# A change to a kernel

A Trainium2 kernel in Tile. Each change is traced through the code before it is run; then its result is given, and at the end why.

## The reference

~~~python
import numpy as np
def setup_inputs():
    batch, seq, dim = 16, 512, 1024
    num_loras = 8
    return {
        "x": np.random.randn(batch, seq, dim).astype(np.float32),
        "router_weights": np.random.randn(dim, num_loras).astype(np.float32),
    }
def reference(x: np.ndarray, router_weights: np.ndarray) -> np.ndarray:
    logits = np.matmul(x, router_weights)
    exp_logits = np.exp(logits - np.max(logits, axis=-1, keepdims=True))
    return (exp_logits / np.sum(exp_logits, axis=-1, keepdims=True)).astype(np.float32)
import numpy as _np_drawn
_drawn = setup_inputs
def setup_inputs():
    _np_drawn.random.seed(160462276)
    return _drawn()
~~~

## The kernel

This version passes the check below.

~~~python
from contextlib import ExitStack
import concourse.bass as bass
import concourse.tile as tile
from concourse import bass_utils, mybir
from concourse.masks import make_identity
from concourse._compat import with_exitstack
@with_exitstack
def kernel_body(
    ctx: ExitStack,
    tc: tile.TileContext,
    x: bass.AP,
    router_weights: bass.AP,
    out: bass.AP,
):
    nc = tc.nc
    P = 128
    B, S, D = x.shape
    D2, N = router_weights.shape
    assert D2 == D
    M = B * S
    fp32 = mybir.dt.float32
    bf16 = mybir.dt.bfloat16
    Exp = mybir.ActivationFunctionType.Exp
    X = mybir.AxisListType.X
    ALU = mybir.AluOpType
    Q, L, T = 4, 32, 4
    G = M // (T * P)
    GB = 4
    NB = G // GB
    W = D // 2
    WB = W // L
    KO = D // P
    TAIL_T = T - 1
    assert G * T * P == M and NB * GB == G
    x_v = x.rearrange("b s d -> (b s) d").rearrange("(t p g) d -> t p g d", t=T, p=P)
    out_v = out.rearrange("b s n -> (b s) n").rearrange(
        "(t q l g) n -> t l q g n", t=T, q=Q, l=L
    )
    out_tail = out.rearrange("b s n -> (b s) n").rearrange("(t p g) n -> t p g n", t=T, p=P)
    const = ctx.enter_context(tc.tile_pool(name="const", bufs=1))
    xpool = ctx.enter_context(tc.tile_pool(name="x", bufs=9))
    xtail = ctx.enter_context(tc.tile_pool(name="xtail", bufs=1))
    tpool = ctx.enter_context(tc.tile_pool(name="xt", bufs=2))
    xtp = ctx.enter_context(tc.tile_pool(name="xT", bufs=2))
    sm = ctx.enter_context(tc.tile_pool(name="sm", bufs=2))
    ps_lt = ctx.enter_context(tc.tile_pool(name="ps_lt", bufs=2, space=bass.MemoryType.PSUM))
    ps_out = ctx.enter_context(tc.tile_pool(name="ps_out", bufs=2, space=bass.MemoryType.PSUM))
    ps_t = ctx.enter_context(tc.tile_pool(name="ps_t", bufs=2, space=bass.MemoryType.PSUM))
    ps_lg = ctx.enter_context(tc.tile_pool(name="ps_lg", bufs=1, space=bass.MemoryType.PSUM))
    LAST = NB - 1
    TAIL_LOADS = [2, 1, 1]
    with tc.manual_schedule():
        xs = {}
        tail = []
        ident_bf = const.tile([P, P], bf16)
        ident = const.tile([P, P], fp32)
        for nb in range(NB):
            for t in range(T):
                if nb == LAST and t == TAIL_T:
                    g = nb * GB
                    for i, r in enumerate(TAIL_LOADS):
                        xb = xtail.tile([P, r, D], bf16, name=f"xl{i}", tag=f"xl{i}")
                        nc.gpsimd.dma_start(out=xb[:], in_=x_v[t, :, g:g + r, :])
                        tail += [(xb, k) for k in range(r)]
                        g += r
                    continue
                xb = xpool.tile([P, GB, D], bf16, name="xb")
                if nb == 0 and t == 0:
                    for k in range(GB):
                        nc.gpsimd.dma_start(out=xb[:, k, :], in_=x_v[t, :, k, :])
                else:
                    nc.gpsimd.dma_start(out=xb[:], in_=x_v[t, :, nb * GB:(nb + 1) * GB, :])
                xs[nb, t] = xb
                if nb == 0 and t == 0:
                    make_identity(nc, ident)
        w_blk = const.tile([P, WB, 2 * N], fp32)
        w_nat = const.tile([P, KO, N], fp32)
        wv = router_weights.rearrange("(b i two) n -> i b (two n)", i=L, two=2)
        for q in range(Q):
            nc.sync.dma_start(out=w_blk[q * L:(q + 1) * L], in_=wv)
        nc.sync.dma_start(
            out=w_nat[:], in_=router_weights.rearrange("(ko ki) n -> ki ko n", ki=P)
        )
        wd = const.tile([P, WB, 2, Q * N], bf16)
        nc.vector.memset(wd[:], 0.0)
        for q in range(Q):
            nc.vector.tensor_copy(
                out=wd[q * L:(q + 1) * L, :, :, q * N:(q + 1) * N],
                in_=w_blk[q * L:(q + 1) * L].rearrange("p b (two n) -> p b two n", two=2),
            )
        w_bf = const.tile([P, KO, N], bf16)
        nc.vector.tensor_copy(out=w_bf[:], in_=w_nat[:])
        nc.vector.tensor_copy(out=ident_bf[:], in_=ident[:])
        fold = const.tile([P, Q * N], fp32)
        nc.vector.reduce_sum(
            fold[:], ident[:].rearrange("p (c j) -> p j c", c=Q), axis=X
        )
        outv = const.tile([P, Q, G, N], fp32)
        out_t = const.tile([P, GB, N], fp32)
        def softmax(lg, rows, dst, np_):
            shape = [np_] + rows
            ax = X
            mx = sm.tile([P] + rows + [1], fp32, name="mx")
            nc.vector.reduce_max(mx[:np_, ..., 0], lg, axis=ax)
            ex = sm.tile([P] + rows + [N], fp32, name="ex")
            nc.vector.tensor_tensor(
                out=ex[:np_], in0=lg, in1=mx[:np_].broadcast_to(shape + [N]), op=ALU.subtract
            )
            ev = sm.tile([P] + rows + [N], fp32, name="ev")
            nc.scalar.activation(ev[:np_], ex[:np_], func=Exp)
            ssum = sm.tile([P] + rows + [1], fp32, name="ssum")
            nc.vector.reduce_sum(ssum[:np_, ..., 0], ev[:np_], axis=ax)
            inv = sm.tile([P] + rows + [1], fp32, name="inv")
            nc.vector.reciprocal(inv[:np_], ssum[:np_])
            nc.vector.tensor_tensor(
                out=dst, in0=ev[:np_], in1=inv[:np_].broadcast_to(shape + [N]), op=ALU.mult
            )
        xts = {}
        def turn(nb, t):
            if t == 0:
                xts[nb] = tpool.tile([P, T, GB, W], fp32, name="xt")
            nc.vector.transpose(
                out=xts[nb][:, t].rearrange("p g w -> p (g w)"),
                in_=xs[nb, t][:].rearrange("p g d -> p (g d)").bitcast(fp32),
            )
        def logits(nb, nt):
            lt = ps_lt.tile([P, T, GB, L], fp32, name="lt")
            xv = xts[nb][:].rearrange("p t g w -> p (t g w)").bitcast(bf16).rearrange(
                "p (t g b l two) -> p t g b l two", t=T, g=GB, b=WB, two=2
            )
            steps = 2 * WB
            for s in range(steps):
                b, two = divmod(s, 2)
                c = s % Q
                nc.tensor.matmul(
                    lt[c * L:(c + 1) * L, 0:nt],
                    lhsT=wd[:, b, two, :],
                    rhs=xv[:, 0:nt, :, b, :, two],
                    start=(s < Q),
                    stop=(s >= steps - Q),
                )
            return lt
        def back(nb, nt, lt):
            lts = sm.tile([P, GB, T, L], fp32, name="lts")
            nc.scalar.copy(lts[:, :, 0:nt, :].rearrange("p g t l -> p t g l"), lt[:, 0:nt])
            po = ps_out.tile([P, GB, Q, N], fp32, name="po")
            for g in range(GB):
                nc.tensor.matmul(
                    po[0:nt * L, g].rearrange("p q n -> p (q n)"),
                    lhsT=lts[:, g, 0:nt, :],
                    rhs=fold[:],
                    start=True,
                    stop=True,
                )
            softmax(
                po[0:nt * L],
                [GB, Q],
                outv[0:nt * L, :, nb * GB:(nb + 1) * GB, :].rearrange("p q g n -> p g q n"),
                nt * L,
            )
        def store(g0, g1, t, eng):
            eng.dma_start(
                out=out_v[t, :, :, g0:g1, :], in_=outv[t * L:(t + 1) * L, :, g0:g1, :]
            )
        lt = {}
        for nb in range(NB):
            nt = T if nb < LAST else TAIL_T
            for t in range(nt):
                turn(nb, t)
                if t == 1 and nb > 0:
                    back(nb - 1, T, lt.pop(nb - 1))
            lt[nb] = logits(nb, nt)
        for t in range(T):
            store(0, LAST * GB, t, nc.sync)
        lg = ps_lg.tile([P, GB, N], fp32, name="lg")
        def project(j, xT):
            for ko in range(KO):
                nc.tensor.matmul(
                    lg[:, j, :], lhsT=xT[:, ko, :], rhs=w_bf[:, ko, :],
                    start=(ko == 0), stop=(ko == KO - 1),
                )
        pend = None
        for j, (xb, k) in enumerate(tail):
            pt = ps_t.tile([P, KO, P], bf16, name="pt")
            for ko in range(KO):
                nc.tensor.transpose(pt[:, ko, :], xb[:, k, ko * P:(ko + 1) * P], ident_bf[:])
            xT = xtp.tile([P, KO, P], bf16, name="xT")
            nc.vector.tensor_copy(out=xT[:], in_=pt[:])
            if pend is not None:
                project(*pend)
            if j == 0:
                back(LAST, TAIL_T, lt.pop(LAST))
                for t in range(TAIL_T):
                    store(LAST * GB, G, t, nc.sync)
            pend = (j, xT)
        project(*pend)
        softmax(lg[:], [GB], out_t[:], P)
        nc.scalar.dma_start(out=out_tail[TAIL_T, :, LAST * GB:G, :], in_=out_t[:])
_INS = ['x', 'router_weights']
_OUTS = [((16, 512, 8), 'float32')]
def kernel(**inputs):
    import numpy as _np
    import concourse.bacc as _bacc
    import concourse.tile as _tile
    from concourse import mybir as _mybir
    from concourse.bass_utils import run_bass_kernel_spmd as _run
    nc = _bacc.Bacc("TRN2", target_bir_lowering=False, num_devices=1)
    arrays, args = {}, []
    for name in _INS:
        a = _np.ascontiguousarray(inputs[name])
        if a.dtype.kind in "iu":
            a = a.astype(_np.int64)
        arrays[f"in_{name}_dram"] = a
        args.append(nc.dram_tensor(f"in_{name}_dram", a.shape, _mybir.dt.from_np(a.dtype), kind="ExternalInput").ap())
    for i, (shape, dtype) in enumerate(_OUTS):
        dt = _mybir.dt.from_np(_np.dtype(dtype))
        args.append(nc.dram_tensor(f"out_{i}_dram", shape, dt, kind="ExternalOutput").ap())
    with _tile.TileContext(nc) as tc:
        kernel_body(tc, *args)
    r = _run(nc, [arrays], core_ids=[0])
    got = tuple(r.results[0][f"out_{i}_dram"] for i in range(len(_OUTS)))
    return got[0]
~~~

## The check

Each version is built for the chip and then run in the instruction-level simulator with its race detector on. The run must end, and the outputs must be finite and agree with the reference within bounds. A version can fail by a data race, a semaphore race, a deadlock, NaN or inf, wrong values, a read of memory that it has not written, or a refusal by the build. The simulator fills memory that was never written with NaN and refuses most reads of bytes that still belong to an earlier tile. Tile gives a tile its slot at its first write; tiles of one tag take their slots in the order in which the code first writes them, while other ready work may be reordered; a deadlock over slots is found when the kernel is built.

## Change 1, to the kernel above

~~~diff
--- before.py
+++ after.py
@@ -26,104 +26,141 @@
     Q, L, T = 4, 32, 4
     G = M // (T * P)
     GB = 4
-    NB = G // GB
+    NB = G // GB - 1
     W = D // 2
     WB = W // L
     KO = D // P
-    TAIL_T = T - 1
-    assert G * T * P == M and NB * GB == G
+    assert G * T * P == M and (NB + 1) * GB == G
     x_v = x.rearrange("b s d -> (b s) d").rearrange("(t p g) d -> t p g d", t=T, p=P)
     out_v = out.rearrange("b s n -> (b s) n").rearrange(
         "(t q l g) n -> t l q g n", t=T, q=Q, l=L
     )
-    out_tail = out.rearrange("b s n -> (b s) n").rearrange("(t p g) n -> t p g n", t=T, p=P)
+    out_tail = out.rearrange("b s n -> (b s) n").rearrange("(t p g) n -> p t g n", t=T, p=P)
+    TAIL = [(0, 0, 4), (1, 0, 2), (1, 2, 2), (2, 0, 2), (2, 2, 1), (2, 3, 1)]
+    TAIL += [(3, k, 1) for k in range(GB)]
+    blocks = [(t, k) for t in range(T) for k in range(GB)]
+    NT = len(blocks)
+    GROUPS = [8, 7, 1]
     const = ctx.enter_context(tc.tile_pool(name="const", bufs=1))
-    xpool = ctx.enter_context(tc.tile_pool(name="x", bufs=9))
-    xtail = ctx.enter_context(tc.tile_pool(name="xtail", bufs=1))
+    bpool = ctx.enter_context(tc.tile_pool(name="xb", bufs=6))
+    tail_pool = ctx.enter_context(tc.tile_pool(name="xtail", bufs=1))
     tpool = ctx.enter_context(tc.tile_pool(name="xt", bufs=2))
-    xtp = ctx.enter_context(tc.tile_pool(name="xT", bufs=2))
+    xtp = ctx.enter_context(tc.tile_pool(name="xT", bufs=4))
     sm = ctx.enter_context(tc.tile_pool(name="sm", bufs=2))
-    ps_lt = ctx.enter_context(tc.tile_pool(name="ps_lt", bufs=2, space=bass.MemoryType.PSUM))
-    ps_out = ctx.enter_context(tc.tile_pool(name="ps_out", bufs=2, space=bass.MemoryType.PSUM))
-    ps_t = ctx.enter_context(tc.tile_pool(name="ps_t", bufs=2, space=bass.MemoryType.PSUM))
-    ps_lg = ctx.enter_context(tc.tile_pool(name="ps_lg", bufs=1, space=bass.MemoryType.PSUM))
-    LAST = NB - 1
-    TAIL_LOADS = [2, 1, 1]
+    ps_lt = ctx.enter_context(tc.tile_pool(name="ps_lt", bufs=1, space=bass.MemoryType.PSUM))
+    ps_out = ctx.enter_context(tc.tile_pool(name="ps_out", bufs=1, space=bass.MemoryType.PSUM))
+    ps_t = ctx.enter_context(tc.tile_pool(name="ps_t", bufs=3, space=bass.MemoryType.PSUM))
+    ps_lg = ctx.enter_context(tc.tile_pool(name="ps_lg", bufs=2, space=bass.MemoryType.PSUM))
+    ps_f = ctx.enter_context(tc.tile_pool(name="ps_f", bufs=1, space=bass.MemoryType.PSUM))
     with tc.manual_schedule():
-        xs = {}
-        tail = []
+        xf = const.tile([P, GB, D], fp32)
+        nc.sync.dma_start(out=xf[:], in_=x_v[0, :, 0:GB, :])
+        w16 = const.tile([WB, L, 2 * N], fp32)
+        w8 = const.tile([KO, P, N], fp32)
+        nc.scalar.dma_start(
+            out=w8[:], in_=router_weights.rearrange("(ko ki) n -> ko ki n", ko=KO)
+        )
+        nc.scalar.dma_start(
+            out=w16[:], in_=router_weights.rearrange("(b i two) n -> b i (two n)", b=WB, two=2)
+        )
+        ident = const.tile([P, P], fp32)
         ident_bf = const.tile([P, P], bf16)
-        ident = const.tile([P, P], fp32)
+        filler = const.tile([P, 512], bf16)
+        wd = const.tile([P, WB, 2, Q * N], bf16)
+        xbs = {(0, 0): bpool.tile([P, GB, D], bf16, name="xb")}
+        n_sw = 0
         for nb in range(NB):
             for t in range(T):
-                if nb == LAST and t == TAIL_T:
-                    g = nb * GB
-                    for i, r in enumerate(TAIL_LOADS):
-                        xb = xtail.tile([P, r, D], bf16, name=f"xl{i}", tag=f"xl{i}")
-                        nc.gpsimd.dma_start(out=xb[:], in_=x_v[t, :, g:g + r, :])
-                        tail += [(xb, k) for k in range(r)]
-                        g += r
+                if (nb, t) == (0, 0):
                     continue
-                xb = xpool.tile([P, GB, D], bf16, name="xb")
-                if nb == 0 and t == 0:
-                    for k in range(GB):
-                        nc.gpsimd.dma_start(out=xb[:, k, :], in_=x_v[t, :, k, :])
-                else:
-                    nc.gpsimd.dma_start(out=xb[:], in_=x_v[t, :, nb * GB:(nb + 1) * GB, :])
-                xs[nb, t] = xb
-                if nb == 0 and t == 0:
+                xb = bpool.tile([P, GB, D], bf16, name="xb")
+                nc.gpsimd.dma_start(out=xb[:], in_=x_v[t, :, nb * GB:(nb + 1) * GB, :])
+                xbs[nb, t] = xb
+                n_sw += 1
+                if n_sw == 2:
                     make_identity(nc, ident)
-        w_blk = const.tile([P, WB, 2 * N], fp32)
-        w_nat = const.tile([P, KO, N], fp32)
-        wv = router_weights.rearrange("(b i two) n -> i b (two n)", i=L, two=2)
+                    nc.gpsimd.memset(wd[:], 0.0)
+                    nc.gpsimd.memset(filler[:], 0.5)
+        tail = {}
+        for i, (t, k0, r) in enumerate(TAIL):
+            xb = tail_pool.tile([P, r, D], bf16, name=f"xl{i}", tag=f"xl{i}")
+            g = NB * GB + k0
+            nc.gpsimd.dma_start(out=xb[:], in_=x_v[t, :, g:g + r, :])
+            for k in range(r):
+                tail[t, k0 + k] = xb[:, k, :]
+        nc.scalar.copy(xbs[0, 0][:], xf[:])
+        nc.vector.tensor_copy(out=ident_bf[:], in_=ident[:])
+        lg = ps_lg.tile([P, 8, N], fp32, name="lg")
+        for n in range(N):
+            nc.tensor.transpose(lg[:, n, :], w8[:, :, n], ident[0:KO, 0:KO])
+        w_bf = const.tile([P, KO, N], bf16)
+        nc.vector.tensor_copy(out=w_bf[:], in_=lg[:].rearrange("p n ko -> p ko n"))
+        w16q = const.tile([WB, Q, L, 2 * N], fp32)
         for q in range(Q):
-            nc.sync.dma_start(out=w_blk[q * L:(q + 1) * L], in_=wv)
-        nc.sync.dma_start(
-            out=w_nat[:], in_=router_weights.rearrange("(ko ki) n -> ki ko n", ki=P)
-        )
-        wd = const.tile([P, WB, 2, Q * N], bf16)
-        nc.vector.memset(wd[:], 0.0)
+            nc.vector.tensor_copy(out=w16q[:, q], in_=w16[:])
+        lt = ps_lt.tile([P, T, GB, L], fp32, name="lt")
+        wt = lt[:].rearrange("p t g l -> p (t g l)")[:, 0:2 * N * WB].rearrange(
+            "p (two n b) -> p two n b", two=2, n=N
+        )
+        for two in range(2):
+            for n in range(N):
+                nc.tensor.transpose(
+                    wt[:, two, n, :],
+                    w16q[:, :, :, two * N + n].rearrange("b q i -> b (q i)"),
+                    ident[0:WB, 0:WB],
+                )
         for q in range(Q):
-            nc.vector.tensor_copy(
-                out=wd[q * L:(q + 1) * L, :, :, q * N:(q + 1) * N],
-                in_=w_blk[q * L:(q + 1) * L].rearrange("p b (two n) -> p b two n", two=2),
-            )
-        w_bf = const.tile([P, KO, N], bf16)
-        nc.vector.tensor_copy(out=w_bf[:], in_=w_nat[:])
-        nc.vector.tensor_copy(out=ident_bf[:], in_=ident[:])
+            for two in range(2):
+                nc.vector.tensor_copy(
+                    out=wd[q * L:(q + 1) * L, :, two, q * N:(q + 1) * N],
+                    in_=wt[q * L:(q + 1) * L, two].rearrange("p n b -> p b n"),
+                )
         fold = const.tile([P, Q * N], fp32)
         nc.vector.reduce_sum(
             fold[:], ident[:].rearrange("p (c j) -> p j c", c=Q), axis=X
         )
-        outv = const.tile([P, Q, G, N], fp32)
-        out_t = const.tile([P, GB, N], fp32)
-        def softmax(lg, rows, dst, np_):
-            shape = [np_] + rows
-            ax = X
+        outv = const.tile([P, Q, NB * GB, N], fp32)
+        out_t = const.tile([P, T, GB, N], fp32)
+        spare = ps_f.tile([P, 512], fp32)
+        def fill(n):
+            for _ in range(n):
+                nc.tensor.matmul(
+                    spare[:], lhsT=filler[:, 0:P], rhs=filler[:], start=True, stop=True
+                )
+        def softmax_steps(lg, rows, dst, last=None):
             mx = sm.tile([P] + rows + [1], fp32, name="mx")
-            nc.vector.reduce_max(mx[:np_, ..., 0], lg, axis=ax)
             ex = sm.tile([P] + rows + [N], fp32, name="ex")
-            nc.vector.tensor_tensor(
-                out=ex[:np_], in0=lg, in1=mx[:np_].broadcast_to(shape + [N]), op=ALU.subtract
-            )
             ev = sm.tile([P] + rows + [N], fp32, name="ev")
-            nc.scalar.activation(ev[:np_], ex[:np_], func=Exp)
             ssum = sm.tile([P] + rows + [1], fp32, name="ssum")
-            nc.vector.reduce_sum(ssum[:np_, ..., 0], ev[:np_], axis=ax)
             inv = sm.tile([P] + rows + [1], fp32, name="inv")
-            nc.vector.reciprocal(inv[:np_], ssum[:np_])
-            nc.vector.tensor_tensor(
-                out=dst, in0=ev[:np_], in1=inv[:np_].broadcast_to(shape + [N]), op=ALU.mult
-            )
+            shape = [P] + rows + [N]
+            def peak():
+                nc.vector.reduce_max(mx[..., 0], lg, axis=X)
+            def power():
+                nc.vector.tensor_tensor(
+                    out=ex[:], in0=lg, in1=mx[:].broadcast_to(shape), op=ALU.subtract
+                )
+                nc.scalar.activation(ev[:], ex[:], func=Exp)
+            def total():
+                nc.vector.reduce_sum(ssum[..., 0], ev[:], axis=X)
+            def recip():
+                nc.vector.reciprocal(inv[:], ssum[:])
+            def scale():
+                nc.vector.tensor_tensor(
+                    out=dst, in0=ev[:], in1=inv[:].broadcast_to(shape), op=ALU.mult
+                )
+                if last is not None:
+                    last()
+            return [peak, power, total, recip, scale]
         xts = {}
         def turn(nb, t):
             if t == 0:
                 xts[nb] = tpool.tile([P, T, GB, W], fp32, name="xt")
             nc.vector.transpose(
                 out=xts[nb][:, t].rearrange("p g w -> p (g w)"),
-                in_=xs[nb, t][:].rearrange("p g d -> p (g d)").bitcast(fp32),
+                in_=xbs[nb, t][:].rearrange("p g d -> p (g d)").bitcast(fp32),
             )
-        def logits(nb, nt):
+        def logits(nb):
             lt = ps_lt.tile([P, T, GB, L], fp32, name="lt")
             xv = xts[nb][:].rearrange("p t g w -> p (t g w)").bitcast(bf16).rearrange(
                 "p (t g b l two) -> p t g b l two", t=T, g=GB, b=WB, two=2
@@ -133,69 +170,129 @@
                 b, two = divmod(s, 2)
                 c = s % Q
                 nc.tensor.matmul(
-                    lt[c * L:(c + 1) * L, 0:nt],
+                    lt[c * L:(c + 1) * L],
                     lhsT=wd[:, b, two, :],
-                    rhs=xv[:, 0:nt, :, b, :, two],
+                    rhs=xv[:, :, :, b, :, two],
                     start=(s < Q),
                     stop=(s >= steps - Q),
                 )
             return lt
-        def back(nb, nt, lt):
+        def copy_out(lt):
             lts = sm.tile([P, GB, T, L], fp32, name="lts")
-            nc.scalar.copy(lts[:, :, 0:nt, :].rearrange("p g t l -> p t g l"), lt[:, 0:nt])
+            nc.scalar.copy(lts[:].rearrange("p g t l -> p t g l"), lt[:])
+            return lts
+        def back(nb, lts):
             po = ps_out.tile([P, GB, Q, N], fp32, name="po")
             for g in range(GB):
                 nc.tensor.matmul(
-                    po[0:nt * L, g].rearrange("p q n -> p (q n)"),
-                    lhsT=lts[:, g, 0:nt, :],
+                    po[:, g].rearrange("p q n -> p (q n)"),
+                    lhsT=lts[:, g],
                     rhs=fold[:],
                     start=True,
                     stop=True,
                 )
-            softmax(
-                po[0:nt * L],
-                [GB, Q],
-                outv[0:nt * L, :, nb * GB:(nb + 1) * GB, :].rearrange("p q g n -> p g q n"),
-                nt * L,
+            def stored():
+                if nb == NB - 1:
+                    for t in range(T):
+                        nc.sync.dma_start(
+                            out=out_v[t, :, :, 0:NB * GB, :], in_=outv[t * L:(t + 1) * L]
+                        )
+            return softmax_steps(
+                po[:], [GB, Q],
+                outv[:, :, nb * GB:(nb + 1) * GB, :].rearrange("p q g n -> p g q n"), stored,
             )
-        def store(g0, g1, t, eng):
-            eng.dma_start(
-                out=out_v[t, :, :, g0:g1, :], in_=outv[t * L:(t + 1) * L, :, g0:g1, :]
+        lt = None
+        later = []
+        for nb in range(NB):
+            for t in range(T):
+                turn(nb, t)
+                if lt is not None:
+                    if t == 0:
+                        later = back(nb - 1, copy_out(lt))
+                    else:
+                        for _ in range(2):
+                            if later:
+                                later.pop(0)()
+            lt = logits(nb)
+        first = [sum(GROUPS[:i]) for i in range(len(GROUPS))]
+        group_of = {a + i: (gr, i) for gr, a in enumerate(first) for i in range(GROUPS[gr])}
+        lgs = {}
+        late = {}
+        def project(j, xT, kos=range(KO)):
+            gr, i = group_of[j]
+            if gr not in lgs:
+                lgs[gr] = ps_lg.tile([P, 8, N], fp32, name="lg")
+            for ko in kos:
+                nc.tensor.matmul(
+                    lgs[gr][:, i, :], lhsT=xT[:, ko, :], rhs=w_bf[:, ko, :],
+                    start=(ko == 0), stop=(ko == KO - 1),
+                )
+            return gr if i == GROUPS[gr] - 1 else None
+        def rows_of(gr):
+            flat = out_t[:].rearrange("p t g n -> p (t g) n")
+            return flat[:, first[gr]:first[gr] + GROUPS[gr], :]
+        def store_tail(t0, t1):
+            nc.sync.dma_start(
+                out=out_tail[:, t0:t1, NB * GB:G, :].rearrange("p t g n -> p t (g n)"),
+                in_=out_t[:, t0:t1].rearrange("p t g n -> p t (g n)"),
             )
-        lt = {}
-        for nb in range(NB):
-            nt = T if nb < LAST else TAIL_T
-            for t in range(nt):
-                turn(nb, t)
-                if t == 1 and nb > 0:
-                    back(nb - 1, T, lt.pop(nb - 1))
-            lt[nb] = logits(nb, nt)
-        for t in range(T):
-            store(0, LAST * GB, t, nc.sync)
-        lg = ps_lg.tile([P, GB, N], fp32, name="lg")
-        def project(j, xT):
+        def done(gr):
+            stored = (lambda: store_tail(0, 2)) if gr == 0 else None
+            later.extend(softmax_steps(lgs[gr][:, 0:GROUPS[gr], :], [GROUPS[gr]], rows_of(gr), stored))
+        pend = []
+        def project_next():
+            gr = project(*pend.pop(0))
+            if gr is not None:
+                done(gr)
+        lts = copy_out(lt)
+        for j, tk in enumerate(blocks):
+            xb = tail[tk]
+            pt = ps_t.tile([P, KO, P], bf16, name="pt")
+            xT = xtp.tile([P, KO, P], bf16, name="xT")
+            if j == NT - 1:
+                while pend:
+                    project_next()
+                for step in later[:2]:
+                    step()
+                del later[:2]
+                H = KO // 2
+                for h in range(2):
+                    for ko in range(h * H, (h + 1) * H):
+                        nc.tensor.transpose(pt[:, ko, :], xb[:, ko * P:(ko + 1) * P], ident_bf[:])
+                    nc.vector.tensor_copy(
+                        out=xT[:, h * H:(h + 1) * H, :], in_=pt[:, h * H:(h + 1) * H, :]
+                    )
+                for h in range(2):
+                    project(j, xT, range(h * H, (h + 1) * H))
+                break
             for ko in range(KO):
-                nc.tensor.matmul(
-                    lg[:, j, :], lhsT=xT[:, ko, :], rhs=w_bf[:, ko, :],
-                    start=(ko == 0), stop=(ko == KO - 1),
-                )
-        pend = None
-        for j, (xb, k) in enumerate(tail):
-            pt = ps_t.tile([P, KO, P], bf16, name="pt")
-            for ko in range(KO):
-                nc.tensor.transpose(pt[:, ko, :], xb[:, k, ko * P:(ko + 1) * P], ident_bf[:])
-            xT = xtp.tile([P, KO, P], bf16, name="xT")
+                nc.tensor.transpose(pt[:, ko, :], xb[:, ko * P:(ko + 1) * P], ident_bf[:])
             nc.vector.tensor_copy(out=xT[:], in_=pt[:])
-            if pend is not None:
-                project(*pend)
-            if j == 0:
-                back(LAST, TAIL_T, lt.pop(LAST))
-                for t in range(TAIL_T):
-                    store(LAST * GB, G, t, nc.sync)
-            pend = (j, xT)
-        project(*pend)
-        softmax(lg[:], [GB], out_t[:], P)
-        nc.scalar.dma_start(out=out_tail[TAIL_T, :, LAST * GB:G, :], in_=out_t[:])
+            if later:
+                later.pop(0)()
+            pend.append((j, xT))
+            if len(pend) > 2:
+                project_next()
+            if j == 1:
+                later = back(NB - 1, lts) + later
+            if j < NT - 2:
+                fill(2)
+        for step in later[:2]:
+            step()
+        del later[:2]
+        gr = len(GROUPS) - 1
+        lg1 = lgs[gr][:, 0, :]
+        low = sm.tile([P, 1], fp32, name="low")
+        nc.vector.reduce_max(low[:], lg1, axis=X, negate=True)
+        ev1 = sm.tile([P, N], fp32, name="ev1")
+        s1 = sm.tile([P, 1], fp32, name="s1")
+        nc.scalar.activation(ev1[:], lg1, func=Exp, bias=low[:], accum_out=s1[:])
+        for step in later:
+            step()
+        nc.vector.tensor_scalar(
+            out=rows_of(gr)[:, 0, :], in0=ev1[:], scalar1=s1[:], scalar2=None, op0=ALU.divide
+        )
+        store_tail(2, 4)
 _INS = ['x', 'router_weights']
 _OUTS = [((16, 512, 8), 'float32')]
 def kernel(**inputs):
~~~

### Trace

1. The diff, hunk by hunk.
- Constants: `NB = G // GB - 1` = 3 (G = 16, GB = 4). `TAIL` holds ten loads for g = 12..15 of every t; `GROUPS = [8, 7, 1]`; NT = 16.
- Pools: `xb` has 6 slots where `x` had 9; `xtail` grows; `xT` has 4. PSUM: ps_lt 1, ps_out 1, ps_t 3, ps_lg 2, ps_f 1.
- Loads: `xf` (fp32) is loaded by SP; `w8` and `w16` by ACT. `xbs[0, 0]` is a tile of tag `xb`, filled by `nc.scalar.copy`. Eleven other `xb` tiles and ten tail tiles are loaded from GpSimd. The memsets of `wd` and `filler` move to GpSimd.
- Weights: PE transposes through `lg` and `lt`, then copies into `w_bf` and `wd`.
- Softmax: split into five deferred steps.
- Main loop: `copy_out` and `back` are split. The tail has 16 blocks, filler matmuls, three groups, and a short softmax for the last block.

2. PSUM. lt is 4·4·32·4 = 2048 bytes, one bank. po is 512 bytes, one bank. pt is 8·128·2 = 2048 bytes, three banks. lg takes two and spare one. The sum is 1+1+3+2+1 = 8 banks, which equals the eight there are.

3. SBUF, bytes per partition: xb 6·8192 = 49152; tail 16 rows·2048 = 32768; xf 16384; xt 2·32768 = 65536; xT 8192; w16q 8192; w8 4096; w16 2048; wd 2048; filler 1024. The small constants (identities, w_bf, fold, outv, out_t) take 3072. sm takes about 6.7 KB. The total is near 199200 against about 208 KiB (212992). It fits with some 13 KiB left.

4. Weight layout. `w16[b, i, two*N+n]` is weight row b·64 + 2i + two. `w16q` repeats it per q, so `wt[q*32+i, two, n, b]` holds the same weight in every quadrant, and the copy puts it at `wd[q*32+i, b, two, q*8+n]`, as before. `wt` uses 2·8·16 = 256 of the tile's 512 columns. `w_bf[ki, ko, n]` comes from `lg[ki, n, ko]` = `w8[ko, ki, n]`. Both are correct. The identity is made on GpSimd before PE reads it, and `wd` is cleared before the copies.

5. Slots of tag `xb`. This needs the order of first writes. The line `xbs = {(0, 0): bpool.tile([P, GB, D], bf16, name="xb")}` only makes a tile; it writes nothing. The loop skips (0,0) with `continue` and writes, through `nc.gpsimd.dma_start(out=xb[:], ...)`, in this order: (0,1), (0,2), (0,3), (1,0), (1,1), (1,2), (1,3), (2,0), (2,1), (2,2), (2,3). Only after these and the ten tail loads comes `nc.scalar.copy(xbs[0, 0][:], xf[:])`. So (0,0), the first created, is the twelfth first write of the tag.

6. Slots by hand, six of them. (0,1), (0,2), (0,3), (1,0), (1,1), (1,2) take all six with nothing to wait for. The seventh write, (1,3), needs a slot back. The only reader of an `xb` tile is `turn(nb, t)`, so (0,1) is returned after `turn(0, 1)`.

7. Question: can `turn(0, 1)` run? The main loop issues `turn(0, 0)` first on VectorE, under `tc.manual_schedule()`, and the Trainium skill describes VectorE's queue as strict FIFO. `turn(0, 0)` reads `xbs[0, 0]`, whose writer is the ACT copy. That copy needs an `xb` slot, and its place is behind (1,3) through (2,3) in the tag's order of first writes.

8. The circle: the copy into (0,0) waits for a slot; the slots are held by (0,1)..(1,2); these are released by turns that sit behind `turn(0, 0)`; `turn(0, 0)` waits for the copy. Does timing give a way out, with the copy taking a slot early? The copy also waits for the 2 MiB load of `xf`, while the first six GpSimd loads need no earlier tile's release; and the order within a tag is the code's order in any case.

9. Would reordering the turns open the circle? If VectorE ran `turn(0, 1)` to `turn(0, 3)` and then the turns of nb = 1 ahead of `turn(0, 0)`, seven slots would come back and (0,0) would get one. That requires the VectorE sequence to leave the written order, inside a block whose schedule is declared manual. Nothing in the printed lines asks for that, so it remains only a residual doubt. The passing version did not need it: its (0,0) was written first, and each of its nine slots came back in turn order.

10. Other slots. `lg`: the weight tile, lgs[0], lgs[1], lgs[2] over two slots. Block j is projected at j+2, so group 0 ends at j = 9 and its steps run at j = 10..14; `power`, the last reader of lgs[0], runs at j = 11. lgs[2] is first written in the j = 15 branch, so it closes. `later` is a FIFO of whole softmaxes; main-loop steps are popped two at t = 1, 2, 3, six places for five steps. `po` and `lt` with one slot each are read out before the next write in the issue order. No circle there.

11. Tail numerics. At j = 15 `pend` holds 13 and 14; project 14 ends group 1; `peak` and `power` run, then `total` and `recip`, then `scale` before `store_tail(2, 4)`. Group 0 stores t = 0, 1, its eight rows. `negate=True` gives -max as the bias, `accum_out` the sum, and the divide finishes the row. `filler` is set before use, and `spare` is never read. Tail tiles have private tags. The output views match `(t p g)`.

12. Weighing. Space, layouts, `lg` slots and the tail hold. The fault is the slot circle on `xb`: `nc.scalar.copy(xbs[0, 0][:], xf[:])` is the twelfth first write of a tag with six slots, yet the first turn needs it. It depends on no data or timing, and it is met when the kernel is built, before any value is computed. The forecast is a deadlock.

Verdict before the run: it deadlocks (chance of passing: 12 in 100).

### Result

The version deadlocked.

~~~text
DeadlockException: Deadlock detected!
Tile xb_119 (needed by I-120, InstDMACopy from kernel.py::77) is waiting for a slot of tag 'xb' (without tag= or offset=, a tile's tag is its name) of pool 'xb' (bufs=6); all of that tag's slots are held by xb_101, xb_103, xb_111, xb_113, xb_115, xb_117.
If the tiles on a line above must be live at the same time, raise bufs= for their tag or give some of them another tag.
  line 315, in kernel: with _tile.TileContext(nc) as tc:
~~~

## Trying a fix

Steps 5 to 8 found this. By the write order, `xb_119` is (1,3), and the six holders `xb_101` to `xb_117` are (0,1) to (1,2), all awaiting turns behind `turn(0, 0)`. The repair makes the copy into `xbs[0, 0]` the tag's first write.

~~~diff
--- before.py
+++ after.py
@@ -69,4 +69,5 @@
         wd = const.tile([P, WB, 2, Q * N], bf16)
         xbs = {(0, 0): bpool.tile([P, GB, D], bf16, name="xb")}
+        nc.scalar.copy(xbs[0, 0][:], xf[:])
         n_sw = 0
         for nb in range(NB):
@@ -89,5 +90,4 @@
             for k in range(r):
                 tail[t, k0 + k] = xb[:, k, :]
-        nc.scalar.copy(xbs[0, 0][:], xf[:])
         nc.vector.tensor_copy(out=ident_bf[:], in_=ident[:])
         lg = ps_lg.tile([P, 8, N], fp32, name="lg")
~~~

The first six writes become (0,0) to (1,1), and (1,2) waits only for `turn(0, 0)`. Each later load then follows a turn already possible. `make_identity` and both memsets precede the first waiting load, and the copy follows the two weight loads on ACT, so neither queue closes a new circle. No space is added. A fault hidden behind the build, in the weight transposes or the tail groups, remains the main risk. Chance of passing: 85 in 100.

The patched version was refused by the build.

~~~text
DOES NOT COMPILE: (TensorScalarPtr: I-733)Source Kernel "kernel:"File "kernel.py",line 292 [INTERNAL_ERROR] [NCC_IXCG864] ISA check failed
 6# 0x00005561D6F7959B in bin/walrus_driver
[cut]
~~~

### A second try, on top of the first

The first fault is gone: the slot deadlock no longer appears, and a refusal that it hid now shows. The message names `TensorScalarPtr`, I-733, kernel line 292, with NCC_IXCG864, "ISA check failed"; the log is cut after the stack. The only printed `tensor_scalar` is the final one, with `scalar1=s1[:]`, a [P, 1] operand, and `op0=ALU.divide`. Change 1 brought it in for the last block. The message does not name the rejected field; the divide is the likely one, since shapes and fp32 operands are ordinary. The repair must still give `ev1` over `s1`. A `reciprocal` followed by a broadcast `tensor_tensor` multiply is the form that `recip` and `scale` already use, and it removes the refused instruction altogether. No other printed line divides.

~~~diff
--- before.py
+++ after.py
@@ -290,6 +290,8 @@
         for step in later:
             step()
-        nc.vector.tensor_scalar(
-            out=rows_of(gr)[:, 0, :], in0=ev1[:], scalar1=s1[:], scalar2=None, op0=ALU.divide
+        inv1 = sm.tile([P, 1], fp32, name="inv1")
+        nc.vector.reciprocal(inv1[:], s1[:])
+        nc.vector.tensor_tensor(
+            out=rows_of(gr)[:, 0, :], in0=ev1[:], in1=inv1[:].broadcast_to([P, N]), op=ALU.mult
         )
         store_tail(2, 4)
~~~

No pointer-scalar divide remains, and both replacement instructions have forms that the earlier softmax already uses, so the refusal should go. The tag `inv1` takes two small slots, well inside the 13 KiB that step 3 leaves. Multiplying by a reciprocal changes only rounding. The residual risk is that another instruction is refused, or that the first run in the simulator exposes a race or wrong values in the weight transposes or tail. Chance of passing: 87 in 100.

The patched version passed the check.

The runs confirm that the early copy ends the deadlock and that the last block's normalization was refused as written; the patched version passes the check, though it was not run on a chip. The patch cures both faults. It gives up the single divide for one more VectorE instruction and keeps the rest of the change. Which field the build refused stays unproven; the divide is only the likely one.

## Why change 1 failed

A tile takes its slot at its first write, and within a tag in code order; that comes from the check's stated terms. Before the change, (0,0) was loaded first, so the first turn waited for nothing behind it.

The second fault has its own rule: being expressible is not being encodable. The build's ISA check refused the final `tensor_scalar`, which takes the pointer scalar `s1[:]` with `ALU.divide`. The kernel before the change normalized by `reciprocal` and a broadcast multiply, which the build accepts.

On a chip. The build stops while the instructions are being ordered, so no program exists and nothing reaches a chip.

The trace in hindsight. The forecast of a deadlock was right, and steps 5 to 8 decided it. The result settles the doubt of step 9: no reordering of the turns opened the circle. Step 11 was wrong on one point: "the divide finishes the row" took the `tensor_scalar` with `ALU.divide` as buildable, and step 12 counted the tail as sound; the build refused that instruction once the deadlock was gone. Step 1 also said that the memset of `filler` moves to GpSimd; `filler` is new in the change, and only the memset of `wd` moves. The layouts, `lg` slots and tail of steps 4, 10 and 11 are otherwise unchanged in the patched version, which passed with them.

To carry over. When a change alters where a tile of a rotating tag is first written, list the first writes of that tag in code order, not the `tile()` calls, and check that each write past the first `bufs` waits only for releases that can come without it. When a change brings in an instruction form that the kernel had not used, count its build as an open risk of its own.
